# A change to a kernel

A Trainium2 kernel in raw Bass. Each change is traced through the code before it is run; then its result is given, and at the end why.

## The inputs

From the reference program:

~~~python
D_MODEL = 1024
BATCH = 1
SEQ = 512
DEPTH = 1
EPS = 1e-6
D_FF = 2816
MLA_HEADS = 8
QK_NOPE = 64
QK_ROPE = 32
V_DIM = 64
Q_LORA = 384
KV_LORA = 256
ROPE_THETA = 10000.0
DIL_PATTERNS = ((128, 1), (512, 4), (2048, 16))
DIL_GROUPS = len(DIL_PATTERNS)
DIL_HEADS_PER_GROUP = 8
DIL_HEADS = DIL_GROUPS * DIL_HEADS_PER_GROUP
DIL_HEAD_DIM = 64
MAX_DIL = max(r for _, r in DIL_PATTERNS)
NUM_BUCKETS = 32
MAX_DISTANCE = 2048
BLK = 128
MLA_WIDTH = MLA_HEADS * V_DIM
DIL_WIDTH = DIL_HEADS_PER_GROUP * DIL_HEAD_DIM
IN_SIZES = (Q_LORA, KV_LORA, QK_ROPE,
            DIL_HEADS * DIL_HEAD_DIM, DIL_HEADS * DIL_HEAD_DIM, DIL_HEADS * DIL_HEAD_DIM,
            D_MODEL, D_MODEL)
D_IN = int(sum(IN_SIZES))
IN_OFFSETS = tuple(int(v) for v in np.cumsum(IN_SIZES)[:-1])
NEG_INF = -1e30
kernel_name = "hybrid_mla_dilated_gated_macaron"
_drawn_inputs = setup_inputs
def setup_inputs(seed: int = 0) -> dict:
    key = jax.random.key(seed)
    ks = jax.random.split(key, 24)
    def w(k, shape, fan_in):
        return jax.random.normal(k, shape, jnp.float32) * (fan_in ** -0.5)
    def gain(k, shape):
        return 1.0 + 0.02 * jax.random.normal(k, shape, jnp.float32)
    x = jax.random.normal(ks[0], (BATCH, SEQ, D_MODEL), jnp.float32)
    offset = jax.random.randint(ks[1], (BATCH, 1), 0, 4096, dtype=jnp.int32)
    positions = offset + jnp.arange(SEQ, dtype=jnp.int32)[None, :]
    L = DEPTH
    return {
        "x": x,
        "positions": positions,
        "rel_bias": 0.5 * jax.random.normal(ks[2], (NUM_BUCKETS, DIL_HEADS), jnp.float32),
        "norm_final": gain(ks[3], (D_MODEL,)),
        "ffn1_norm": gain(ks[4], (L, D_MODEL)),
        "ffn1_w_gate": w(ks[5], (L, D_MODEL, D_FF), D_MODEL),
        "ffn1_w_up": w(ks[6], (L, D_MODEL, D_FF), D_MODEL),
        "ffn1_w_down": w(ks[7], (L, D_FF, D_MODEL), D_FF),
        "mix_norm": gain(ks[8], (L, D_MODEL)),
        "w_in": w(ks[9], (L, D_MODEL, D_IN), D_MODEL),
        "b_gate": 0.01 * jax.random.normal(ks[10], (L, 2 * D_MODEL), jnp.float32),
        "q_norm": gain(ks[11], (L, Q_LORA)),
        "w_uq": w(ks[12], (L, Q_LORA, MLA_HEADS * (QK_NOPE + QK_ROPE)), Q_LORA),
        "kv_norm": gain(ks[13], (L, KV_LORA)),
        "w_ukv": w(ks[14], (L, KV_LORA, MLA_HEADS * (QK_NOPE + V_DIM)), KV_LORA),
        "w_br_mla": w(ks[15], (L, MLA_WIDTH, D_MODEL), MLA_WIDTH),
        "w_br_dil": w(ks[16], (L, DIL_WIDTH, D_MODEL), DIL_WIDTH),
        "w_out": w(ks[17], (L, D_MODEL, D_MODEL), D_MODEL),
        "ffn2_norm": gain(ks[18], (L, D_MODEL)),
        "ffn2_w_gate": w(ks[19], (L, D_MODEL, D_FF), D_MODEL),
        "ffn2_w_up": w(ks[20], (L, D_MODEL, D_FF), D_MODEL),
        "ffn2_w_down": w(ks[21], (L, D_FF, D_MODEL), D_FF),
    }
def setup_inputs(seed=0):
    import zlib
    import numpy as np
    out = dict(_drawn_inputs(seed))
    spreads = {}
    factors = {'norm_final': 8.997,
     'ffn1_norm': 6.653,
     'mix_norm': 8.0,
     'b_gate': 64.0,
     'q_norm': 8.0,
     'kv_norm': 8.0,
     'ffn2_norm': 20.25}
    for name, (base, spread) in spreads.items():
        noise = np.random.default_rng([zlib.crc32(name.encode()), seed]).standard_normal(out[name].shape)
        drawn = base * np.exp(spread * noise) if base else spread * noise
        out[name] = __import__('jax').numpy.asarray(drawn.astype(out[name].dtype))
    for name, factor in factors.items():
        out[name] = (out[name] * factor).astype(out[name].dtype)
    return out
~~~

## The kernel

This version passes the check below. Parts that the changes do not touch are left out, as marked.

~~~python
import math
from contextlib import ExitStack
import concourse.bass as bass
import numpy as np
from concourse import mybir
F32 = mybir.dt.float32
F32R = mybir.dt.float32r
I32 = mybir.dt.int32
ALU = mybir.AluOpType
ACT = mybir.ActivationFunctionType
AX = mybir.AxisListType
P = 128
SEQ = 512
BLOCKS = SEQ // P
D_MODEL = 1024
KM = D_MODEL // P
D_FF = 2816
KF = D_FF // P
EPS = 1e-6
MLA_HEADS, QK_NOPE, QK_ROPE, V_DIM = 8, 64, 32, 64
QK_DIM = QK_NOPE + QK_ROPE
Q_LORA, KV_LORA = 384, 256
KQ, KKV = Q_LORA // P, KV_LORA // P
ROPE_THETA = 10000.0
GROUPS, GROUP_HEADS, HEAD_DIM = 3, 8, 64
PAIRS = GROUP_HEADS // 2
DIL_QKV = GROUPS * GROUP_HEADS * HEAD_DIM
NUM_BUCKETS, MAX_DISTANCE = 32, 2048
STRIDES = (1, 4, 16)
NEG_INF = -1e30
MLA_SCALE = QK_DIM ** -0.5
DIL_SCALE = HEAD_DIM ** -0.5
# ... lines 33 to 39 left out
TWO_PI = _few_bits(2 * math.pi, 9, 4)
IN_KV = Q_LORA
IN_ROPE = IN_KV + KV_LORA
IN_Q = IN_ROPE + QK_ROPE
IN_K = IN_Q + DIL_QKV
IN_V = IN_K + DIL_QKV
IN_GATES = IN_V + DIL_QKV
TILES = 8
HALF = TILES // 2
RAW, SPLIT = 4, 2
DOWN_PARTS = ((0, 8), (8, 15), (15, 22))
LORA_TILES = KQ + KKV
WARM_UP = 6
UP_BANKS = 4
UP_SAFE = 3
PIECES = {}
CHUNKS = {}
# ... lines 57 to 67 left out
def first_chunk(h):
    return CHUNKS["mla"] + 3 * h
def gate_chunk(h):
    return CHUNKS["mla"] + 3 * h + 5
LATENTS = (KQ, KQ + 1, 0, 1, 2, None)
C_IDENT, C_ONES, C_EXPAND, C_FOLD = 0, P, 2 * P, 2 * P + SEQ
C_MOD = C_FOLD + SEQ
C_DIV = C_MOD + BLOCKS
C_CAUSAL = C_DIV + BLOCKS
C_FREQ = C_CAUSAL + P
C_TURN, C_PHASE, C_SIGN, C_EPS = C_FREQ + 1, C_FREQ + 2, C_FREQ + 3, C_FREQ + 4
C_END = C_FREQ + 5
G_FFN1, G_MIX, G_FFN2, G_FINAL, G_Q, G_KV = 0, KM, 2 * KM, 3 * KM, 4 * KM, 4 * KM + KQ
G_BIAS = G_KV + KKV
G_END = G_BIAS + 2 * KM
# ... lines 83 to 85 left out
COPIES = 16
DMA_SCRATCH = 8192
SMALL_AT, TILES_AT = (DMA_SCRATCH + 128) // 4, 16384 // 4
# ... lines 89 to 94 left out
def shape_constants():
    c = np.zeros((P, C_END), np.float32)
    p = np.arange(P)
    j = np.arange(SEQ)
    c[:, C_IDENT:C_IDENT + P] = np.eye(P)
    c[:, C_ONES:C_ONES + P] = 1.0
    c[:, C_EXPAND:C_EXPAND + SEQ] = p[:, None] == j[None, :] // 4
    c[:, C_MOD:C_MOD + BLOCKS] = p[:, None] % 4 == np.arange(4)
    c[:, C_FOLD:C_FOLD + SEQ] = p[:, None] == (4 * (j % P) + j // P)[None, :] % P
    c[:, C_DIV:C_DIV + BLOCKS] = p[:, None] // 32 == np.arange(4)
    c[:, C_CAUSAL:C_CAUSAL + P] = np.where(p[None, :] <= p[:, None], 0.0, NEG_INF)
    freq = 1.0 / ROPE_THETA ** (np.arange(0, QK_ROPE, 2, dtype=np.float32) / np.float32(QK_ROPE))
    for row in range(QK_NOPE, P):
        c[row, C_FREQ] = freq.astype(np.float32)[row % 16]
        cosine = row < QK_DIM
        c[row, C_TURN] = 0.25 if cosine else 0.0
        c[row, C_PHASE] = math.pi / 2 if cosine else 0.0
        c[row, C_SIGN] = -1.0 if QK_DIM <= row < QK_DIM + 16 else 1.0
    c[:, C_EPS] = EPS
    onehot = np.zeros((NUM_BUCKETS, T5_END), np.float32)
    mask = np.full((GROUP_HEADS, T5_END), NEG_INF, np.float32)
    for g, stride in enumerate(STRIDES):
        apart = (T5_LEN[g] + 1) // 2 + (P // 2 if g == 0 else 0) - 1 - np.arange(T5_LEN[g])
        unit = 4 if g == 2 else 1
        ok = (apart >= 0) & (apart <= P) & (apart % unit == 0)
        bucket = t5_bucket(np.maximum(apart, 0) // unit * stride)
        at = T5_AT[g] + np.arange(T5_LEN[g])
        onehot[bucket[ok], at[ok]] = 1.0
        mask[:, at[ok]] = 0.0
    return c, onehot, mask
def decoder_layer(nc, x_t, positions, rel_bias, gains_in, tables, onehot_in, mask_in, ffn, w_latent, w_lora_up,
# ... lines 126 to 128 left out
    def sb(name, shape, dt=F32):
        return ctx.enter_context(nc.sbuf_tensor(name, shape, dt))
    def shared(name, shape, dt=F32):
        manager = nc.sbuf_tensor(name, shape, dt)
        held.append(manager)
        return manager.__enter__()
    def give_back(n):
        for _ in range(n):
            held.pop().__exit__(None, None, None)
    def sem(name):
        return ctx.enter_context(nc.semaphore(name))
    with ctx:
        const = sb("const", [P, C_END])
# ... lines 142 to 145 left out
        neg_top = sb("neg_top", [P, 4 * BLOCKS])
        total = sb("total", [P, 4 * BLOCKS])
        mla_stats = sb("mla_stats", [P, 4, BLOCKS])
        small = sum(-(-n // 8) * 8 for n in (C_END, G_END, 2 * KM, 2 * GROUPS * 2 * 2 * BLOCKS, GROUPS * 4 * BLOCKS,
                                              4 * BLOCKS, 4 * BLOCKS, 4 * BLOCKS))
        sb("pad", [P, TILES_AT - SMALL_AT - small])
        x = sb("x", [P, KM, SEQ])
        act_hi = sb("act_hi", [P, KM, SEQ], F32R)
        act_lo = sb("act_lo", [P, KM, SEQ], F32R)
        raw = sb("raw", [P, RAW, TILES * P])
        w_hi = sb("w_hi", [P, SPLIT, TILES * P], F32R)
        w_lo = sb("w_lo", [P, SPLIT, TILES * P], F32R)
        rstd = sb("rstd", [P, SEQ])
        sumsq = sb("sumsq", [P, SEQ])
        square = sb("square", [P, SEQ])
        work = sb("work", [P, 4, SEQ])
        rope = sb("rope", [P, SEQ])
        first_squares = (square[:, :], work[:, 1, :])
        ident = const[:, C_IDENT:C_IDENT + P]
        ones = const[:, C_ONES:C_ONES + P]
        causal = const[:, C_CAUSAL:C_CAUSAL + P]
        exchanged = work[:, 3, 0:6 * 4 * 2 * BLOCKS]
        hid_hi = shared("hid_hi", [P, KF, SEQ], F32R)
        hid_lo = shared("hid_lo", [P, KF, SEQ], F32R)
        give_back(2)
        shared("hid_head", [P, KF + KF // 2, SEQ])
        position_i = shared("position_i", [P, SEQ], I32)
        turns = shared("turns", [P, SEQ])
        t5_onehot = shared("t5_onehot", [NUM_BUCKETS, T5_END])
        t5_mask = shared("t5_mask", [GROUP_HEADS, T5_END])
        t5_row = shared("t5_row", [GROUP_HEADS, T5_END])
        t5_rel = shared("t5_rel", [NUM_BUCKETS, GROUPS * GROUP_HEADS])
        give_back(7)
        mixed = shared("mixed", [P, 2 * PAIRS, SEQ])
        gates = shared("gates", [P, 2 * KM, SEQ])
        probs_t = shared("probs_t", [P, 2, SEQ])
# ... lines 182 to 208 left out
        bank = [ctx.enter_context(nc.psum_tensor(f"bank{i}", [P, SEQ], F32)) for i in range(8)]
        raw_loaded = [sem(f"raw_loaded{i}") for i in range(RAW)]
        hi_ready, lo_ready = sem("hi_ready"), sem("lo_ready")
        piece_done = sem("piece_done")
        inner_done, chunk_taken = sem("inner_done"), sem("chunk_taken")
        x_loaded = [sem(f"x_loaded{k}") for k in range(KM)]
        gains_loaded, scalars_loaded = sem("gains_loaded"), sem("scalars_loaded")
        zeros_ready, position_loaded = sem("zeros_ready"), sem("position_loaded")
        const_loaded, table_loaded = sem("const_loaded"), sem("table_loaded")
        act_rounded, act_split = sem("act_rounded"), sem("act_split")
        squared, sumsq_added = sem("squared"), sem("sumsq_added")
        norm_full, root_ready, rstd_ready = sem("norm_full"), sem("root_ready"), sem("rstd_ready")
        silu_ready, hid_rounded, hid_split = sem("silu_ready"), sem("hid_rounded"), sem("hid_split")
        angle_ready, rows_ready = sem("angle_ready"), sem("rows_ready")
        setup_act, setup_pe = sem("setup_act"), sem("setup_pe")
        skew_stored = sem("skew_stored")
        bias_loaded = [sem(f"bias_loaded{g}") for g in range(GROUPS)]
        own = sem("own")
# ... lines 227 to 238 left out
        def load(sp, s, d, source, tiles):
            if s >= RAW:
                sp.wait_ge(lo_ready, s + d - (RAW - 1))
            sp.dma_start(raw[:, s % RAW, 0:tiles * P], source).then_inc(raw_loaded[s % RAW], 16)
        def split_hi(act, s, d, tiles):
            act.wait_ge(raw_loaded[s % RAW], 16 * (s // RAW + 1) + 16 // RAW * d)
            if s >= SPLIT:
                act.wait_ge(piece_done, s + d - (SPLIT - 1))
            nc.scalar.activation(w_hi[:, s % SPLIT, 0:tiles * P], raw[:, s % RAW, 0:tiles * P],
                                 ACT.Copy).then_inc(hi_ready, 1)
        def split_lo(dve, s, d, tiles):
            dve.wait_ge(hi_ready, s + d + 1)
            nc.vector.tensor_tensor(w_lo[:, s % SPLIT, 0:tiles * P], raw[:, s % RAW, 0:tiles * P],
                                    w_hi[:, s % SPLIT, 0:tiles * P].bitcast(F32),
                                    ALU.subtract).then_inc(lo_ready, 1)
        def multiply(s, tiles, out, hi, lo, start=True, stop=True, before=None):
            last = None
            for k, t in enumerate(tiles):
                if before is not None:
                    before(k)
                a = w_hi[:, s % SPLIT, t * P:(t + 1) * P]
                b = w_lo[:, s % SPLIT, t * P:(t + 1) * P]
                first, end = start and k == 0, stop and k == len(tiles) - 1
                nc.tensor.matmul(out, a, hi(k), start=first, stop=False)
                nc.tensor.matmul(out, a, lo(k), start=False, stop=False)
                last = nc.tensor.matmul(out, b, hi(k), start=False, stop=end)
            return last
        def free_chunk(pe, c, banks=2):
            pe.wait_ge(chunk_taken, c + 1 - banks)
        block = ctx.enter_context(nc.Block())
        @block.sync
        def _(sp):
            def load_up_turn(f, turn, i):
                for q in range(4):
                    if f == 0 and turn == 0 and q < 2:
                        continue
                    source = ffn[f][0][bass.ds(4 * (turn + i) + q, 1)]
                    load(sp, PIECES[f"up{f + 1}"] + 4 * turn + q, 4 * i, source.rearrange("a p n -> p (a n)"), TILES)
            def load_down(f):
                with sp.Fori(0, KM // 4) as i:
                    for m in range(4):
                        row = ffn[f][1][bass.ds(4 * i + m, 1)].rearrange("a p n -> p (a n)")
                        for part, (a, b) in enumerate(DOWN_PARTS):
                            load(sp, PIECES[f"down{f + 1}"] + 3 * m + part, 12 * i, row[:, a * P:b * P], b - a)
            def load_ffn(f):
                load_up_turn(f, 0, 0)
                with sp.Fori(0, KF // 2 - 1) as i:
                    load_up_turn(f, 1, i)
                load_down(f)
            for k in range(KM):
                sp.dma_start(x[:, k, :], x_t[k]).then_inc(x_loaded[k], 16)
                if k in (0, HALF - 1):
                    load(sp, k // (HALF - 1), 0, ffn[0][0][k // (HALF - 1)], TILES)
            load_ffn(0)
            for q in range(6):
                load(sp, PIECES["latent"] + q, 0, w_latent[q], TILES)
            s = PIECES["mla"]
            load(sp, s, 0, w_lora_up[0], LORA_TILES)
            load(sp, s + 1, 0, w_mla_gates[0], TILES)
            with sp.Fori(0, PAIRS - 1) as i:
                for h in range(2):
                    up, gate = (w[bass.ds(2 * i + h + 1, 1)].rearrange("a p n -> p (a n)") for w in (w_lora_up, w_mla_gates))
                    load(sp, s + 2 + 2 * h, 4 * i, up, LORA_TILES)
                    load(sp, s + 3 + 2 * h, 4 * i, gate, TILES)
            load(sp, s + 2 * MLA_HEADS - 2, 0, w_lora_up[MLA_HEADS - 1], LORA_TILES)
            load(sp, s + 2 * MLA_HEADS - 1, 0, w_mla_gates[MLA_HEADS - 1], TILES)
            with sp.Fori(0, PAIRS) as i:
                for q in range(10):
                    load(sp, PIECES["dil"] + q, 12 * i, w_dil[bass.ds(i, 1), q].rearrange("a p n -> p (a n)"), TILES)
                last_gate = w_dil[bass.ds(i, 1), 10].rearrange("a p n -> p (a n)")
                for part in range(2):
                    load(sp, PIECES["dil"] + 10 + part, 12 * i, last_gate[:, part * HALF * P:(part + 1) * HALF * P], HALF)
            for phase, source in (("merge", w_branches), ("out", w_out)):
                with sp.Fori(0, KM // 4) as i:
                    for q in range(4):
                        load(sp, PIECES[phase] + q, 4 * i, source[bass.ds(4 * i + q, 1)].rearrange("a p n -> p (a n)"), TILES)
            load_ffn(1)
            for k in range(KM):
                sp.wait_ge(y_ready, k + 1)
                sp.dma_start(y_t[k], x[:, k, :]).then_inc(stored, 16)
            sp.wait_ge(stored, 16 * KM)
        @block.gpsimd
        def _(pool):
            pool.dma_start(position_i[QK_NOPE:P, :], positions.to_broadcast([P - QK_NOPE, SEQ])).then_inc(position_loaded, 16)
            pool.dma_start(const[:, 0:C_FREQ], tables[:, 0:C_FREQ]).then_inc(const_loaded, 16)
            pool.dma_start(t5_onehot[:, :], onehot_in).then_inc(table_loaded, 16)
            pool.dma_start(t5_mask[:, :], mask_in).then_inc(table_loaded, 16)
            pool.dma_start(t5_rel[:, :], rel_bias).then_inc(table_loaded, 16)
            pool.wait_ge(rows_ready, 1)
            row = t5_row[:, :].rearrange("h (a n) -> h a n", a=1).to_broadcast([GROUP_HEADS, COPIES, T5_END])
            pool.dma_start(skew.rearrange("c h n -> h c n"), row).then_inc(skew_stored, 16)
            pool.wait_ge(skew_stored, 16)
            pool.wait_ge(piece_done, PIECES["mla"] + 2 * MLA_HEADS - 1)
            for g, width in enumerate((2 * P, P, P)):
                for first in range(0, P, COPIES):
                    source = bass.AP(skew.tensor, T5_AT[g] + P - 1 - first,
                                     [[GROUP_HEADS * T5_END - 1, COPIES], [T5_END, GROUP_HEADS], [1, width]])
                    rows = slice(first, first + COPIES)
                    table = bias0[rows, :, :] if g == 0 else bias12[rows, g - 1, :, :]
                    pool.dma_start(table, source).then_inc(bias_loaded[g], 16)
        @block.tensor
        def _(pe):
            def norm(k, source, out):
                pe.wait_ge(const_loaded, 16)
                pe.wait_ge(sumsq_added, k)
                nc.tensor.matmul(out, ones, source, start=True, stop=True).then_inc(norm_full, 1)
            def up_turn(f, turn, i, first=False):
                for q in range(4):
                    s = PIECES[f"up{f + 1}"] + 4 * turn + q
                    half = q % 2
                    c = CHUNKS[f"up{f + 1}"] + 4 * turn + q - half
                    gate, up = bank[c % UP_BANKS][:, :], bank[(c + 1) % UP_BANKS][:, :]
                    if half == 0 and c >= UP_BANKS:
                        free_chunk(pe, c + 1 + 4 * i, UP_BANKS)
                    pe.wait_ge(lo_ready, s + 4 * i + 1)
                    for k in range(HALF):
                        row = HALF * half + k
                        if first and q < 2:
                            pe.wait_ge(act_split, (0, 2 * KM + KQ + KKV)[f] + row + 1)
                        if first and f == 0 and q == 2 and k == 2:
                            norm(KM, sumsq[:, :], bank[7][:, :])
                        for w, moving in ((w_hi, act_hi), (w_hi, act_lo), (w_lo, act_hi)):
                            for out, tile in ((gate, k), (up, HALF + k)):
                                last = nc.tensor.matmul(out, w[:, s % SPLIT, tile * P:(tile + 1) * P], moving[:, row, :],
                                                        start=row == 0 and w is w_hi and moving is act_hi,
                                                        stop=row == KM - 1 and w is w_lo)
                    last.then_inc(piece_done, 1)
                    if first and f and q == 0:
                        norm(3 * KM + KQ + KKV, sumsq[:, :], bank[7][:, :])
                    if first and f == 0 and q == 2:
                        pe.wait_ge(table_loaded, 48)
                        for g in range(GROUPS):
                            last = nc.tensor.matmul(bank[4 + g][0:GROUP_HEADS, 0:T5_LEN[g]],
                                                    t5_rel[:, g * GROUP_HEADS:(g + 1) * GROUP_HEADS],
                                                    t5_onehot[:, T5_AT[g]:T5_AT[g] + T5_LEN[g]], start=True, stop=True)
                        last.then_inc(setup_pe, 1)
            def down_turn(f, turn, i):
                for m in range(4):
                    c = CHUNKS[f"down{f + 1}"] + 4 * turn + m
                    free_chunk(pe, c + 4 * i)
                    for part, (a, b) in enumerate(DOWN_PARTS):
                        s = PIECES[f"down{f + 1}"] + 12 * turn + 3 * m + part
                        pe.wait_ge(lo_ready, s + 12 * i + 1)
                        pe.wait_ge(hid_split, KF * f + b)
                        multiply(s, range(b - a), bank[c % 2][:, :], lambda k: hid_hi[:, a + k, :],
                                 lambda k: hid_lo[:, a + k, :], start=part == 0, stop=part == 2).then_inc(piece_done, 1)
            def ffn_products(f):
                up_turn(f, 0, 0, first=True)
                with pe.Fori(0, KF // 2 - 1) as i:
                    up_turn(f, 1, i)
                with pe.Fori(0, 2) as i:
                    down_turn(f, 0, i)
            def project(s, d, c, bank_of, before=None):
                free_chunk(pe, c)
                pe.wait_ge(lo_ready, s + d + 1)
                multiply(s, range(TILES), bank_of, lambda k: act_hi[:, k, :], lambda k: act_lo[:, k, :],
                         before=before).then_inc(piece_done, 1)
            pe.wait_ge(zeros_ready, 1)
            for _ in range(WARM_UP):
                nc.tensor.matmul(bank[7][:, :], work[:, 0, 0:P], work[:, 0, :], start=True, stop=True)
# ... lines 399 to 611 left out
            with pe.Fori(0, KM // 4) as i:
                for q in range(4):
                    s, c = PIECES["out"] + q, CHUNKS["out"] + q
                    free_chunk(pe, c + 4 * i)
                    pe.wait_ge(lo_ready, s + 4 * i + 1)
                    multiply(s, range(TILES), bank[c % 2][:, :], lambda k: merged_hi[:, k, :], lambda k: merged_lo[:, k, :],
                             before=(lambda k: pe.wait_ge(merged_split, k + 1)) if q == 0 else None).then_inc(piece_done, 1)
            ffn_products(1)
            pe.wait_ge(sumsq_added, 4 * KM + KQ + KKV - 1)
            nc.tensor.matmul(bank[7][:, :], ones, sumsq[:, :], start=True, stop=False)
            pe.wait_ge(squared, 4 * KM + KQ + KKV)
            nc.tensor.matmul(bank[7][:, :], ones, square[:, :], start=False, stop=True).then_inc(norm_full, 1)
        @block.scalar
        def _(act):
            act.dma_start(gains[:, :], gains_in).then_inc(gains_loaded, 16)
            act.dma_start(const[:, C_FREQ:C_END], tables[:, C_FREQ:C_END]).then_inc(scalars_loaded, 16)
            def round_scaled(source, gain, hi):
                act.wait_ge(gains_loaded, 16)
                nc.scalar.activation(hi, source, ACT.Copy, scale=gain).then_inc(act_rounded, 1)
            def round_chunk(k, source, gain, hi):
                if hi is not None:
                    round_scaled(source, gain, hi)
                act.wait_ge(gains_loaded, 16)
                if not isinstance(k, int) or k:
                    act.wait_ge(sumsq_added, k)
                nc.scalar.activation(square[:, :], source, ACT.Square).then_inc(squared, 1)
            def root(n, sums, features, out):
                act.wait_ge(scalars_loaded, 16)
                act.wait_ge(norm_full, n + 1)
                nc.scalar.activation(out, sums, ACT.Sqrt, bias=const[:, C_EPS:C_EPS + 1],
                                     scale=1.0 / features).then_inc(root_ready, 1)
            def up_turn(f, turn, i, first=False, last=False):
                for j in range(2):
                    s = PIECES[f"up{f + 1}"] + 4 * turn + 2 * j
                    c = CHUNKS[f"up{f + 1}"] + 4 * turn + 2 * j
                    if first and j == 0:
                        if f:
                            split_hi(act, s + 1, 0, TILES)
                            split_hi(act, s + 2, 0, TILES)
                        root((0, 4)[f], bank[7][:, :], D_MODEL, square[:, :])
                    else:
                        split_hi(act, s + 2, 4 * i, TILES)
                    if not (last and j):
                        split_hi(act, s + 3, 4 * i, TILES)
                    act.wait_ge(chunk_taken, c + 4 * i + 1)
                    nc.scalar.activation(work[:, 1, :], work[:, 0, :], ACT.Silu).then_inc(silu_ready, 1)
                    act.wait_ge(chunk_taken, c + 4 * i + 2)
                    nc.scalar.activation(hid_hi[:, bass.ds(2 * i + 2 * turn + j, 1), :],
                                         work[:, 3:4, :], ACT.Copy).then_inc(hid_rounded, 1)
            def down_turn(f, turn, i, gain, final):
                for m in range(4):
                    for part in range(3):
                        s = PIECES[f"down{f + 1}"] + 12 * turn + 3 * m + part
                        if not (final and m == 3 and part == 2):
                            following = DOWN_PARTS[(part + 1) % 3]
                            split_hi(act, s + 1, 12 * i, following[1] - following[0])
                    act.wait_ge(chunk_taken, CHUNKS[f"down{f + 1}"] + 4 * turn + m + 4 * i + 1)
                    k = 4 * turn + m
                    chunk = bass.ds(4 * i + k, 1)
                    before = (KM, 3 * KM + KQ + KKV)[f]
                    if final and m == 2:
                        nc.scalar.activation(mla_stats[:, 0, 0:1], const[:, C_EPS:C_EPS + 1], ACT.Sqrt)
                    if gain is None:
                        round_chunk(4 * i + k + before, x[:, chunk, :], None, None)
                    else:
                        round_chunk(4 * i + k + before, x[:, chunk, :], gains[:, bass.ds(4 * i + k + gain, 1)],
                                    act_hi[:, chunk, :])
            for k in range(KM):
                act.wait_ge(x_loaded[k], 16)
                round_scaled(x[:, k, :], gains[:, G_FFN1 + k:G_FFN1 + k + 1], act_hi[:, k, :])
                if k in (0, HALF - 1):
                    split_hi(act, k // (HALF - 1), 0, TILES)
            for k in range(KM):
                if k >= 2:
                    act.wait_ge(sumsq_added, k - 1)
                nc.scalar.activation(first_squares[k % 2], x[:, k, :], ACT.Square).then_inc(squared, 1)
                if k == 3:
                    split_hi(act, 2, 0, TILES)
            nc.scalar.mul(half_bias[:, :], gains[:, G_BIAS:G_BIAS + 2 * KM], 0.5).then_inc(setup_act, 1)
            up_turn(0, 0, 0, first=True)
            with act.Fori(0, KF // 2 - 2) as i:
# ... lines 693 to 695 left out
            nc.scalar.activation(rope[QK_NOPE:P, :], rope[QK_NOPE:P, :], ACT.Sin,
                                 scale=const[QK_NOPE:P, C_SIGN:C_SIGN + 1]).then_inc(setup_act, 1)
            with act.Fori(0, 2) as i:
                down_turn(0, 0, i, G_MIX, False)
# ... lines 700 to 830 left out
        def _(dve):
            count = {"before": 0, "turn": 0, "earlier": 0, "per": 0}
            def one():
                count["turn"] += 1
                return 1
            def so_far():
                return count["before"] + count["turn"] + count["earlier"]
# ... lines 838 to 842 left out
            def split_scaled(k, source, gain, hi, lo):
                dve.wait_ge(act_rounded, k + 1)
                nc.vector.scalar_tensor_tensor(out=lo, in0=source, scalar=gain, in1=hi.bitcast(F32),
                                               op0=ALU.mult, op1=ALU.subtract).then_inc(act_split, 1)
# ... lines 847 to 855 left out
            def reciprocal_root(n, root, out):
                dve.wait_ge(root_ready, n + 1)
                nc.vector.reciprocal(out, root).then_inc(rstd_ready, 1)
                dve.wait_ge(rstd_ready, n + 1)
            def rotation_angles(q):
                rows = slice(QK_NOPE, P)
                a, n = rope[rows, :], turns[rows, :]
                def less_turns(part):
                    dve.wait_ge(own, so_far())
                    nc.vector.scalar_tensor_tensor(out=a, in0=n, scalar=-part, in1=a, op0=ALU.mult,
                                                   op1=ALU.add).then_inc(own, one())
                if q == 0:
                    dve.wait_ge(position_loaded, 16)
                    dve.wait_ge(scalars_loaded, 16)
                    nc.vector.tensor_copy(n, position_i[rows, :]).then_inc(own, one())
                    dve.wait_ge(own, so_far())
                    nc.vector.tensor_scalar(a, n, const[rows, C_FREQ:C_FREQ + 1], None, ALU.mult).then_inc(own, one())
                elif q == 1:
                    dve.wait_ge(own, so_far())
                    nc.vector.tensor_scalar(n, a, 1.0 / (2 * math.pi), const[rows, C_TURN:C_TURN + 1],
                                            ALU.mult, ALU.add).then_inc(own, one())
                    for magic in (1.5 * 2 ** 23, -1.5 * 2 ** 23):
                        dve.wait_ge(own, so_far())
                        nc.vector.tensor_scalar(n, n, magic, None, ALU.add).then_inc(own, one())
                elif q == 2:
                    for part in TWO_PI:
                        less_turns(part)
                else:
                    dve.wait_ge(own, so_far())
                    nc.vector.tensor_scalar(a, a, const[rows, C_PHASE:C_PHASE + 1], None, ALU.add).then_inc(own, one())
                    dve.wait_ge(own, so_far())
                    nc.vector.tensor_scalar(a, a, 3.1415925, -3.1415925, ALU.min, ALU.max).then_inc(angle_ready, 1)
# ... lines 888 to 894 left out
            def up_turn(f, turn, i, first=False, rotate=False, last=False):
                for j in range(2):
                    s = PIECES[f"up{f + 1}"] + 4 * turn + 2 * j
                    c = CHUNKS[f"up{f + 1}"] + 4 * turn + 2 * j
                    hidden = KF * f + 2 * turn + j
                    if first and j == 0:
                        if f:
                            split_lo(dve, s + 1, 0, TILES)
                            split_lo(dve, s + 2, 0, TILES)
                        reciprocal_root((0, 4)[f], square[:, :], rstd[:, :])
                    else:
                        split_lo(dve, s + 2, 4 * i, TILES)
                    if rotate:
                        rotation_angles(2 * j)
                    dve.wait_ge(piece_done, s + 4 * i + 2)
                    nc.vector.tensor_tensor(work[:, 0, :], bank[c % UP_BANKS][:, :], rstd[:, :], ALU.mult).then_inc(chunk_taken, 1)
                    if not (last and j):
                        split_lo(dve, s + 3, 4 * i, TILES)
                    dve.wait_ge(silu_ready, hidden + 2 * i + 1)
                    nc.vector.tensor_tensor(work[:, 2, :], work[:, 1, :], rstd[:, :], ALU.mult).then_inc(own, one())
                    dve.wait_ge(own, so_far())
                    nc.vector.tensor_tensor(work[:, 3, :], bank[(c + 1) % UP_BANKS][:, :], work[:, 2, :], ALU.mult).then_inc(chunk_taken, 1)
                    chunk = bass.ds(2 * i + 2 * turn + j, 1)
                    dve.wait_ge(chunk_taken, c + 4 * i + 2)
                    dve.wait_ge(hid_rounded, hidden + 2 * i + 1)
                    nc.vector.tensor_tensor(hid_lo[:, chunk, :], work[:, 3:4, :], hid_hi[:, chunk, :].bitcast(F32),
                                            ALU.subtract).then_inc(hid_split, 1)
                    if rotate:
                        rotation_angles(2 * j + 1)
                        if j:
                            bias_rows()
            def down_turn(f, turn, i, gain, final):
                for m in range(4):
                    for part in range(3):
                        s = PIECES[f"down{f + 1}"] + 12 * turn + 3 * m + part
                        if not (final and m == 3 and part == 2):
                            following = DOWN_PARTS[(part + 1) % 3]
                            split_lo(dve, s + 1, 12 * i, following[1] - following[0])
                    c = CHUNKS[f"down{f + 1}"] + 4 * turn + m
                    k = 4 * turn + m
                    chunk = bass.ds(4 * i + k, 1)
                    dve.wait_ge(piece_done, s + 12 * i + 1)
                    nc.vector.scalar_tensor_tensor(out=x[:, chunk, :], in0=bank[c % 2][:, :].rearrange("p (a n) -> p a n", a=1),
                                                   scalar=0.5, in1=x[:, chunk, :],
                                                   op0=ALU.mult, op1=ALU.add).then_inc(chunk_taken, 1)
                    dve.wait_ge(chunk_taken, c + 4 * i + 1)
                    before = (KM, 3 * KM + KQ + KKV)[f]
                    hi, lo, g = None, None, None
                    if gain is not None:
                        hi, lo, g = act_hi[:, chunk, :], act_lo[:, chunk, :], gains[:, bass.ds(4 * i + k + gain, 1)]
                    if not (final and m == 3):
                        split_chunk(4 * i + k + before, x[:, chunk, :], g, hi, lo, sumsq[:, :], False)
            def clear_sums():
                nc.vector.memset(sumsq[:, :], 0.0).then_inc(own, one())
                dve.wait_ge(own, so_far())
            def gate_take(p, parity, before):
                dve.wait_ge(piece_done, p)
                if before is not None:
                    dve.wait_ge(gate_ready, before)
                nc.vector.tensor_tensor(work[:, 0, :], bank[parity][:, :], rstd[:, :], ALU.mult).then_inc(chunk_taken, 1)
            nc.vector.memset(work[:, 0, :], 0.0).then_inc(zeros_ready, 1)
            for k in range(KM):
                split_scaled(k, x[:, k, :], gains[:, G_FFN1 + k:G_FFN1 + k + 1], act_hi[:, k, :], act_lo[:, k, :])
                if k in (0, HALF - 1):
                    split_lo(dve, k // (HALF - 1), 0, TILES)
            for k in range(KM):
                dve.wait_ge(squared, k + 1)
                if k == 0:
                    nc.vector.tensor_copy(sumsq[:, :], first_squares[0]).then_inc(sumsq_added, 1)
                else:
                    dve.wait_ge(sumsq_added, k)
                    nc.vector.tensor_tensor(sumsq[:, :], sumsq[:, :], first_squares[k % 2], ALU.add).then_inc(sumsq_added, 1)
                if k == 3:
                    split_lo(dve, 2, 0, TILES)
            up_turn(0, 0, 0, first=True)
            up_turn(0, 1, 0, rotate=True)
            with dve.Fori(0, UP_SAFE) as i:
# ... lines 972 to 1253 left out
def _tiles(w):
    k, n = w.shape
    return w.reshape(k // P, P, n // P, P).transpose(2, 1, 0, 3).reshape(n // P, P, k)
def _swapped(w):
    half = QK_ROPE // 2
    return np.concatenate([w, w[:, half:], w[:, :half]], axis=1)
def kernel(**inputs):
    import concourse.bacc as bacc
    from concourse.bass_utils import run_bass_kernel_spmd
    given = {k: np.asarray(v) for k, v in inputs.items()}
    arrays = {}
    def put(name, a):
        arrays[name] = np.ascontiguousarray(a)
    put("x_t", given["x"][0].T.reshape(KM, P, SEQ))
# ... lines 1268 to 1272 left out
    for name, a in zip(("tables", "onehot", "t5_masks"), shape_constants()):
        put(name, a)
    for f in ("ffn1", "ffn2"):
        gate, up = (_tiles(given[f"{f}_w_{w}"][0]).reshape(KF, P, 2, HALF * P) for w in ("gate", "up"))
        put(f"{f}_up", np.concatenate([gate, up], axis=3).transpose(0, 2, 1, 3).reshape(2 * KF, P, TILES * P))
        put(f"{f}_down", _tiles(given[f"{f}_w_down"][0]))
    w_in = given["w_in"][0]
    rotary = _swapped(w_in[:, IN_ROPE:IN_Q])
# ... lines 1281 to 1296 left out
        rows.append(np.concatenate([_tiles(query)[0], up_kv[h]], axis=1))
# ... lines 1298 to 1301 left out
    a = {n: nc.dram_tensor("in_" + n, v.shape, mybir.dt.from_np(v.dtype), kind="ExternalInput").ap() for n, v in arrays.items()}
    skew = nc.dram_tensor("skew", (COPIES, GROUP_HEADS, T5_END), F32, kind="Internal").ap()
    y_t = nc.dram_tensor("y_t", (KM, P, SEQ), F32, kind="ExternalOutput").ap()
    ffn = [[a[f"{f}_{w}"] for w in ("up", "down")] for f in ("ffn1", "ffn2")]
# ... lines 1306 to 1311 left out
~~~

## The check

Each version is built for the chip and then run in the instruction-level simulator with its race detector on. The run must end, and the outputs must be finite and agree with the reference within bounds. A version can fail by a data race, a semaphore race, a deadlock, NaN or inf, wrong values, a read of memory that it has not written, or a refusal by the build. The simulator fills memory that was never written with NaN and refuses most reads of bytes that still belong to an earlier tile.

## Change 1, to the kernel above

~~~diff
--- before.py
+++ after.py
@@ -49,7 +49,7 @@
 RAW, SPLIT = 4, 2
 DOWN_PARTS = ((0, 8), (8, 15), (15, 22))
 LORA_TILES = KQ + KKV
-WARM_UP = 6
+WARM_UP = 3
 UP_BANKS = 4
 UP_SAFE = 3
 PIECES = {}
@@ -146,8 +146,10 @@
         neg_top = sb("neg_top", [P, 4 * BLOCKS])
         total = sb("total", [P, 4 * BLOCKS])
         mla_stats = sb("mla_stats", [P, 4, BLOCKS])
+        token_root = sb("token_root", [P, 2 * BLOCKS])
+        token_rstd = sb("token_rstd", [P, 2 * BLOCKS])
         small = sum(-(-n // 8) * 8 for n in (C_END, G_END, 2 * KM, 2 * GROUPS * 2 * 2 * BLOCKS, GROUPS * 4 * BLOCKS,
-                                              4 * BLOCKS, 4 * BLOCKS, 4 * BLOCKS))
+                                              4 * BLOCKS, 4 * BLOCKS, 4 * BLOCKS, 2 * BLOCKS, 2 * BLOCKS))
         sb("pad", [P, TILES_AT - SMALL_AT - small])
         x = sb("x", [P, KM, SEQ])
         act_hi = sb("act_hi", [P, KM, SEQ], F32R)
@@ -160,7 +162,6 @@
         square = sb("square", [P, SEQ])
         work = sb("work", [P, 4, SEQ])
         rope = sb("rope", [P, SEQ])
-        first_squares = (square[:, :], work[:, 1, :])
         ident = const[:, C_IDENT:C_IDENT + P]
         ones = const[:, C_ONES:C_ONES + P]
         causal = const[:, C_CAUSAL:C_CAUSAL + P]
@@ -168,14 +169,16 @@
         hid_hi = shared("hid_hi", [P, KF, SEQ], F32R)
         hid_lo = shared("hid_lo", [P, KF, SEQ], F32R)
         give_back(2)
-        shared("hid_head", [P, KF + KF // 2, SEQ])
+        first_squares = shared("first_squares", [P, HALF, 2 * SEQ])
+        pair_sum = shared("pair_sum", [P, 2 * SEQ])
+        shared("hid_head", [P, KF + KF // 2 - 2 * HALF - 2, SEQ])
         position_i = shared("position_i", [P, SEQ], I32)
         turns = shared("turns", [P, SEQ])
         t5_onehot = shared("t5_onehot", [NUM_BUCKETS, T5_END])
         t5_mask = shared("t5_mask", [GROUP_HEADS, T5_END])
         t5_row = shared("t5_row", [GROUP_HEADS, T5_END])
         t5_rel = shared("t5_rel", [NUM_BUCKETS, GROUPS * GROUP_HEADS])
-        give_back(7)
+        give_back(9)
         mixed = shared("mixed", [P, 2 * PAIRS, SEQ])
         gates = shared("gates", [P, 2 * KM, SEQ])
         probs_t = shared("probs_t", [P, 2, SEQ])
@@ -218,6 +221,9 @@
         act_rounded, act_split = sem("act_rounded"), sem("act_split")
         squared, sumsq_added = sem("squared"), sem("sumsq_added")
         norm_full, root_ready, rstd_ready = sem("norm_full"), sem("root_ready"), sem("rstd_ready")
+        rstd_spread = sem("rstd_spread")
+        half_loaded, half_hi, half_lo = sem("half_loaded"), sem("half_hi"), sem("half_lo")
+        pair_added = sem("pair_added")
         silu_ready, hid_rounded, hid_split = sem("silu_ready"), sem("hid_rounded"), sem("hid_split")
         angle_ready, rows_ready = sem("angle_ready"), sem("rows_ready")
         setup_act, setup_pe = sem("setup_act"), sem("setup_pe")
@@ -285,10 +291,19 @@
                 with sp.Fori(0, KF // 2 - 1) as i:
                     load_up_turn(f, 1, i)
                 load_down(f)
-            for k in range(KM):
+            def load_x(k):
                 sp.dma_start(x[:, k, :], x_t[k]).then_inc(x_loaded[k], 16)
-                if k in (0, HALF - 1):
-                    load(sp, k // (HALF - 1), 0, ffn[0][0][k // (HALF - 1)], TILES)
+            load_x(0)
+            sp.dma_start(raw[:, 0, 0:HALF * P], ffn[0][0][0][:, 0:HALF * P]).then_inc(half_loaded, 16)
+            load_x(1)
+            sp.dma_start(raw[:, 0, HALF * P:TILES * P], ffn[0][0][0][:, HALF * P:TILES * P]).then_inc(raw_loaded[0], 16)
+            load_x(2)
+            load_x(3)
+            sp.wait_ge(x_loaded[0], 16)
+            load(sp, 1, 0, ffn[0][0][1], TILES)
+            for k in range(HALF, KM):
+                sp.wait_ge(x_loaded[k - 3], 16)
+                load_x(k)
             load_ffn(0)
             for q in range(6):
                 load(sp, PIECES["latent"] + q, 0, w_latent[q], TILES)
@@ -319,8 +334,9 @@
             sp.wait_ge(stored, 16 * KM)
         @block.gpsimd
         def _(pool):
+            pool.wait_ge(x_loaded[HALF], 16)
+            pool.dma_start(const[:, 0:C_FREQ], tables[:, 0:C_FREQ]).then_inc(const_loaded, 16)
             pool.dma_start(position_i[QK_NOPE:P, :], positions.to_broadcast([P - QK_NOPE, SEQ])).then_inc(position_loaded, 16)
-            pool.dma_start(const[:, 0:C_FREQ], tables[:, 0:C_FREQ]).then_inc(const_loaded, 16)
             pool.dma_start(t5_onehot[:, :], onehot_in).then_inc(table_loaded, 16)
             pool.dma_start(t5_mask[:, :], mask_in).then_inc(table_loaded, 16)
             pool.dma_start(t5_rel[:, :], rel_bias).then_inc(table_loaded, 16)
@@ -342,6 +358,17 @@
                 pe.wait_ge(const_loaded, 16)
                 pe.wait_ge(sumsq_added, k)
                 nc.tensor.matmul(out, ones, source, start=True, stop=True).then_inc(norm_full, 1)
+            def token_sums(source, out, start=True, stop=True):
+                for b in range(BLOCKS):
+                    last = nc.tensor.matmul(out[:, b:b + 1], source[:, b * P:(b + 1) * P], ones[:, 0:1],
+                                            start=start and b == 0, stop=stop, skip_group_check=True)
+                return last
+            def spread(n, source, out):
+                pe.wait_ge(rstd_ready, n + 1)
+                for b in range(BLOCKS):
+                    last = nc.tensor.matmul(out[:, b * P:(b + 1) * P], source[:, b:b + 1].to_broadcast([P, P]), ident,
+                                            start=True, stop=True, skip_group_check=True)
+                last.then_inc(rstd_spread, 1)
             def up_turn(f, turn, i, first=False):
                 for q in range(4):
                     s = PIECES[f"up{f + 1}"] + 4 * turn + q
@@ -350,15 +377,24 @@
                     gate, up = bank[c % UP_BANKS][:, :], bank[(c + 1) % UP_BANKS][:, :]
                     if half == 0 and c >= UP_BANKS:
                         free_chunk(pe, c + 1 + 4 * i, UP_BANKS)
-                    pe.wait_ge(lo_ready, s + 4 * i + 1)
+                    if first and f == 0 and q == 0:
+                        pe.wait_ge(half_lo, 1)
+                    else:
+                        pe.wait_ge(lo_ready, s + 4 * i + 1)
                     for k in range(HALF):
                         row = HALF * half + k
+                        if first and f == 0 and q == 0 and k == HALF // 2:
+                            pe.wait_ge(lo_ready, 1)
                         if first and q < 2:
                             pe.wait_ge(act_split, (0, 2 * KM + KQ + KKV)[f] + row + 1)
-                        if first and f == 0 and q == 2 and k == 2:
-                            norm(KM, sumsq[:, :], bank[7][:, :])
+                        if first and f == 0 and q == 2 and k == 1:
+                            pe.wait_ge(const_loaded, 16)
+                            pe.wait_ge(sumsq_added, KM)
+                            token_sums(sumsq, bank[7]).then_inc(norm_full, 1)
+                        if first and f == 0 and q == 3 and k == 0:
+                            spread(0, token_rstd, bank[7])
                         for w, moving in ((w_hi, act_hi), (w_hi, act_lo), (w_lo, act_hi)):
-                            for out, tile in ((gate, k), (up, HALF + k)):
+                            for out, tile in ((gate, 2 * k), (up, 2 * k + 1)):
                                 last = nc.tensor.matmul(out, w[:, s % SPLIT, tile * P:(tile + 1) * P], moving[:, row, :],
                                                         start=row == 0 and w is w_hi and moving is act_hi,
                                                         stop=row == KM - 1 and w is w_lo)
@@ -375,12 +411,12 @@
             def down_turn(f, turn, i):
                 for m in range(4):
                     c = CHUNKS[f"down{f + 1}"] + 4 * turn + m
-                    free_chunk(pe, c + 4 * i)
+                    free_chunk(pe, c + 4 * i, UP_BANKS)
                     for part, (a, b) in enumerate(DOWN_PARTS):
                         s = PIECES[f"down{f + 1}"] + 12 * turn + 3 * m + part
                         pe.wait_ge(lo_ready, s + 12 * i + 1)
                         pe.wait_ge(hid_split, KF * f + b)
-                        multiply(s, range(b - a), bank[c % 2][:, :], lambda k: hid_hi[:, a + k, :],
+                        multiply(s, range(b - a), bank[c % UP_BANKS][:, :], lambda k: hid_hi[:, a + k, :],
                                  lambda k: hid_lo[:, a + k, :], start=part == 0, stop=part == 2).then_inc(piece_done, 1)
             def ffn_products(f):
                 up_turn(f, 0, 0, first=True)
@@ -625,6 +661,8 @@
         def _(act):
             act.dma_start(gains[:, :], gains_in).then_inc(gains_loaded, 16)
             act.dma_start(const[:, C_FREQ:C_END], tables[:, C_FREQ:C_END]).then_inc(scalars_loaded, 16)
+            act.wait_ge(zeros_ready, 1)
+            nc.scalar.activation(mla_stats[:, 0, 0:1], work[:, 0, 0:1], ACT.Sqrt)
             def round_scaled(source, gain, hi):
                 act.wait_ge(gains_loaded, 16)
                 nc.scalar.activation(hi, source, ACT.Copy, scale=gain).then_inc(act_rounded, 1)
@@ -648,7 +686,9 @@
                         if f:
                             split_hi(act, s + 1, 0, TILES)
                             split_hi(act, s + 2, 0, TILES)
-                        root((0, 4)[f], bank[7][:, :], D_MODEL, square[:, :])
+                            root(4, bank[7][:, :], D_MODEL, square[:, :])
+                        else:
+                            root(0, bank[7][:, 0:BLOCKS], D_MODEL, token_root[:, 0:BLOCKS])
                     else:
                         split_hi(act, s + 2, 4 * i, TILES)
                     if not (last and j):
@@ -676,17 +716,26 @@
                     else:
                         round_chunk(4 * i + k + before, x[:, chunk, :], gains[:, bass.ds(4 * i + k + gain, 1)],
                                     act_hi[:, chunk, :])
+            def square_pair(j):
+                nc.scalar.activation(first_squares[:, j, :].rearrange("p (a n) -> p a n", a=2), x[:, 2 * j:2 * j + 2, :],
+                                     ACT.Square).then_inc(squared, 2)
             for k in range(KM):
                 act.wait_ge(x_loaded[k], 16)
                 round_scaled(x[:, k, :], gains[:, G_FFN1 + k:G_FFN1 + k + 1], act_hi[:, k, :])
-                if k in (0, HALF - 1):
-                    split_hi(act, k // (HALF - 1), 0, TILES)
-            for k in range(KM):
-                if k >= 2:
-                    act.wait_ge(sumsq_added, k - 1)
-                nc.scalar.activation(first_squares[k % 2], x[:, k, :], ACT.Square).then_inc(squared, 1)
-                if k == 3:
-                    split_hi(act, 2, 0, TILES)
+                if k == 0:
+                    act.wait_ge(half_loaded, 16)
+                    nc.scalar.activation(w_hi[:, 0, 0:HALF * P], raw[:, 0, 0:HALF * P], ACT.Copy).then_inc(half_hi, 1)
+                elif k == 1:
+                    act.wait_ge(raw_loaded[0], 16)
+                    nc.scalar.activation(w_hi[:, 0, HALF * P:TILES * P], raw[:, 0, HALF * P:TILES * P],
+                                         ACT.Copy).then_inc(hi_ready, 1)
+                elif k == 3:
+                    split_hi(act, 1, 0, TILES)
+                elif k in (5, 7):
+                    square_pair((k - 5) // 2)
+            split_hi(act, 2, 0, TILES)
+            square_pair(2)
+            square_pair(3)
             nc.scalar.mul(half_bias[:, :], gains[:, G_BIAS:G_BIAS + 2 * KM], 0.5).then_inc(setup_act, 1)
             up_turn(0, 0, 0, first=True)
             with act.Fori(0, KF // 2 - 2) as i:
@@ -901,14 +950,19 @@
                         if f:
                             split_lo(dve, s + 1, 0, TILES)
                             split_lo(dve, s + 2, 0, TILES)
-                        reciprocal_root((0, 4)[f], square[:, :], rstd[:, :])
+                            reciprocal_root(4, square[:, :], rstd[:, :])
+                        else:
+                            reciprocal_root(0, token_root[:, 0:BLOCKS], token_rstd[:, 0:BLOCKS])
+                            split_lo(dve, s + 3, 0, TILES)
+                            dve.wait_ge(rstd_spread, 1)
+                            nc.vector.tensor_copy(rstd[:, :], bank[7][:, :])
                     else:
                         split_lo(dve, s + 2, 4 * i, TILES)
                     if rotate:
                         rotation_angles(2 * j)
                     dve.wait_ge(piece_done, s + 4 * i + 2)
                     nc.vector.tensor_tensor(work[:, 0, :], bank[c % UP_BANKS][:, :], rstd[:, :], ALU.mult).then_inc(chunk_taken, 1)
-                    if not (last and j):
+                    if not (last and j) and not (first and f == 0 and j == 0):
                         split_lo(dve, s + 3, 4 * i, TILES)
                     dve.wait_ge(silu_ready, hidden + 2 * i + 1)
                     nc.vector.tensor_tensor(work[:, 2, :], work[:, 1, :], rstd[:, :], ALU.mult).then_inc(own, one())
@@ -934,7 +988,7 @@
                     k = 4 * turn + m
                     chunk = bass.ds(4 * i + k, 1)
                     dve.wait_ge(piece_done, s + 12 * i + 1)
-                    nc.vector.scalar_tensor_tensor(out=x[:, chunk, :], in0=bank[c % 2][:, :].rearrange("p (a n) -> p a n", a=1),
+                    nc.vector.scalar_tensor_tensor(out=x[:, chunk, :], in0=bank[c % UP_BANKS][:, :].rearrange("p (a n) -> p a n", a=1),
                                                    scalar=0.5, in1=x[:, chunk, :],
                                                    op0=ALU.mult, op1=ALU.add).then_inc(chunk_taken, 1)
                     dve.wait_ge(chunk_taken, c + 4 * i + 1)
@@ -955,17 +1009,25 @@
             nc.vector.memset(work[:, 0, :], 0.0).then_inc(zeros_ready, 1)
             for k in range(KM):
                 split_scaled(k, x[:, k, :], gains[:, G_FFN1 + k:G_FFN1 + k + 1], act_hi[:, k, :], act_lo[:, k, :])
-                if k in (0, HALF - 1):
-                    split_lo(dve, k // (HALF - 1), 0, TILES)
-            for k in range(KM):
-                dve.wait_ge(squared, k + 1)
                 if k == 0:
-                    nc.vector.tensor_copy(sumsq[:, :], first_squares[0]).then_inc(sumsq_added, 1)
-                else:
-                    dve.wait_ge(sumsq_added, k)
-                    nc.vector.tensor_tensor(sumsq[:, :], sumsq[:, :], first_squares[k % 2], ALU.add).then_inc(sumsq_added, 1)
-                if k == 3:
-                    split_lo(dve, 2, 0, TILES)
+                    dve.wait_ge(half_hi, 1)
+                    nc.vector.tensor_tensor(w_lo[:, 0, 0:HALF * P], raw[:, 0, 0:HALF * P],
+                                            w_hi[:, 0, 0:HALF * P].bitcast(F32), ALU.subtract).then_inc(half_lo, 1)
+                elif k == 1:
+                    dve.wait_ge(hi_ready, 1)
+                    nc.vector.tensor_tensor(w_lo[:, 0, HALF * P:TILES * P], raw[:, 0, HALF * P:TILES * P],
+                                            w_hi[:, 0, HALF * P:TILES * P].bitcast(F32), ALU.subtract).then_inc(lo_ready, 1)
+                elif k == 3:
+                    split_lo(dve, 1, 0, TILES)
+            dve.wait_ge(squared, 4)
+            nc.vector.tensor_tensor(pair_sum[:, :], first_squares[:, 0, :], first_squares[:, 1, :], ALU.add).then_inc(pair_added, 1)
+            split_lo(dve, 2, 0, TILES)
+            for j in (2, 3):
+                dve.wait_ge(squared, 2 * j + 2)
+                dve.wait_ge(pair_added, j - 1)
+                nc.vector.tensor_tensor(pair_sum[:, :], pair_sum[:, :], first_squares[:, j, :], ALU.add).then_inc(pair_added, 1)
+            dve.wait_ge(pair_added, 3)
+            nc.vector.tensor_tensor(sumsq[:, :], pair_sum[:, 0:SEQ], pair_sum[:, SEQ:2 * SEQ], ALU.add).then_inc(sumsq_added, KM)
             up_turn(0, 0, 0, first=True)
             up_turn(0, 1, 0, rotate=True)
             with dve.Fori(0, UP_SAFE) as i:
@@ -1273,8 +1335,8 @@
     for name, a in zip(("tables", "onehot", "t5_masks"), shape_constants()):
         put(name, a)
     for f in ("ffn1", "ffn2"):
-        gate, up = (_tiles(given[f"{f}_w_{w}"][0]).reshape(KF, P, 2, HALF * P) for w in ("gate", "up"))
-        put(f"{f}_up", np.concatenate([gate, up], axis=3).transpose(0, 2, 1, 3).reshape(2 * KF, P, TILES * P))
+        gate, up = (_tiles(given[f"{f}_w_{w}"][0]).reshape(KF, P, 2, HALF, 1, P) for w in ("gate", "up"))
+        put(f"{f}_up", np.concatenate([gate, up], axis=4).transpose(0, 2, 1, 3, 4, 5).reshape(2 * KF, P, TILES * P))
         put(f"{f}_down", _tiles(given[f"{f}_w_down"][0]))
     w_in = given["w_in"][0]
     rotary = _swapped(w_in[:, IN_ROPE:IN_Q])
~~~

### Trace

1. The diff, in order.
- `WARM_UP` falls from 6 to 3 (bank 7).
- New `token_root` and `token_rstd`; `small` grows, so `pad` shrinks.
- `first_squares` and the new `pair_sum` become shared buffers over the start of `hid_hi`; `hid_head` shrinks; `give_back(9)`.
- New semaphores: `rstd_spread`, `half_loaded`, `half_hi`, `half_lo`, `pair_added`.
- SP: x loads and piece 0 are reordered, with piece 0 in two halves of raw slot 0.
- Pool waits for `x_loaded[HALF]` and loads the constants first.
- PE: `token_sums` and `spread` on bank 7, half-piece waits, gate/up tiles interleaved.
- Down products use `bank[c % UP_BANKS]` with `free_chunk(..., UP_BANKS)`, on PE and DVE.
- ACT: an early Sqrt into `mla_stats`, a token-wise `root`, `square_pair`, split halves.
- DVE: a token-wise reciprocal, piece 3 split early, `rstd` copied from bank 7, pair sums.
- Host: ffn up weights repacked.

2. Space. The small tensors round to 1424+56+16+96+48+16+16+16 = 1688 floats, now 1704 with two more 8-float tensors. `TILES_AT - SMALL_AT` is 4096-2080 = 2016, so `pad` is 312 floats and the later addresses stay put. In the shared region, `first_squares` takes 4·1024 floats (8 rows of 512), `pair_sum` 2 rows, `hid_head` 33-10 = 23 rows: still 33 rows. `position_i` keeps its place. Nine tensors are held and nine given back.

3. Does a hidden-chunk write overtake reads of `first_squares`? ACT writes `hid_hi` row 0 after `chunk_taken` 2. That follows DVE work after the `sumsq` add, whose `sumsq_added` feeds PE's `norm_full`. The pair reads precede that add on DVE. Closed.

4. Piece 0. The first half lands with `half_loaded` 16, the second with `raw_loaded[0]` 16. ACT rounds columns 0:512 at k=0 (`half_hi`) and 512:1024 at k=1 (`hi_ready` 1). DVE follows with `half_lo` 1 and `lo_ready` 1. PE begins on `half_lo` 1; rows k=0,1 use tiles 0..3, exactly the first half, and k=2 waits for `lo_ready` 1. Piece 4 reuses raw slot 0 after `lo_ready` 1 and expects `raw_loaded[0]` at 32, consistent with one 16 from piece 0.

5. Repacking: gate and up become (KF,P,2,4,1,P), joined on axis 4 to (KF,P,2,4,2,P), transposed to (KF,2,P,4,2,P). Tile 2k is gate and 2k+1 is up, as PE reads them.

6. Could the first turn deadlock? SP loads x 0..3 and pieces 0 and 1 with waits only on earlier x. Pool waits for `x_loaded[4]`, which SP issues after `x_loaded[1]`. ACT's `split_hi(2)` needs `piece_done` 1; PE reaches that with `act_split` 4 and `lo_ready` 1. Then `squared` goes 2, 4, 6, 8; DVE waits at 4, 6, 8, with `pair_added` at 1, 2, 3. `sumsq_added` reaches 8, its old total. PE q=2 needs `lo_ready` 3 and `sumsq_added` 8, then raises `norm_full`. ACT's root gives `root_ready` 1, DVE gives `rstd_ready` 1. ACT's `split_hi(3)` needs `piece_done` 2; DVE's `split_lo(3)` gives `lo_ready` 4; PE q=3 then runs `spread`, giving `rstd_spread` 1. No cycle.

7. Increments of 2 and 8 on compute semaphores: the Trainium skill's overview gives compute semaphores as incrementing by 1, but states no refusal of a larger amount. This stays a minor doubt.

8. `token_sums`: the stationary is a [128,128] block of `sumsq`, the moving operand `ones[:, 0:1]`, the output one column. Only b=0 starts, clearing bank 7's bits; columns 1..3 then overwrite. `spread`: stationary[k,m] = rstd[k], times the identity, gives out[m,n] = rstd[n]. Each block's `start=True` clears bits, not data, per the Trainium skill's PSUM page. ACT's read of bank 7 is behind `root_ready`, then `rstd_ready`, so `spread` does not overtake it. Columns 0:4 of the token tensors are written before being read.

9. Down banks: `CHUNKS` values partly lie in lines left out, but up already placed chunk c in bank c%4. The new wait is `chunk_taken >= c-3`, so chunk c-4, the bank's last user, has been taken. A later two-bank chunk c waits for c-1, meaning all chunks up to c-2 are taken; a chunk c-1 has the other parity and a different bank. Uses of banks 2 and 3 inside left-out lines cannot be judged.

10. The early Sqrt reads `work[:, 0, 0:1]` after `zeros_ready` 1, with all of that row written by the memset. DVE's next write of `work[:, 0]` comes long after later ACT increments, and ACT is a FIFO. Closed.

11. The `rstd` replacement. Formerly `reciprocal_root` wrote `rstd` with `.then_inc(rstd_ready, 1)` and then ran `dve.wait_ge(rstd_ready, n + 1)`. Now that wait guards only `token_rstd`. The write of `rstd` is `nc.vector.tensor_copy(rstd[:, :], bank[7][:, :])`, with no increment. What orders it before the next reader?
- `rotate` is false in the first turn.
- The next wait is `dve.wait_ge(piece_done, s + 4 * i + 2)`, i.e. `piece_done` 2 with s=0.
- PE raised it at the end of q=1, before `spread` in q=3, so it is already met and PE did not depend on the copy.
- The next datapath instruction is `tensor_tensor(work[:, 0, :], bank[0], rstd[:, :], ALU.mult)`, which reads all of `rstd`.

12. Can queue order on DVE close this? The Trainium skill's Vector engine page says the DRAIN does not make a same-engine read-after-write safe: with no semaphore and no intervening DVE operation, the tail of a tile just written was measured stale. Here no operation intervenes and no semaphore is raised. The other printed dependent DVE pairs carry a wait. So two accesses to `rstd`, a write and a read, have nothing between them, on every schedule.

13. Weighing. Loads, packing, PSUM sums and the wait chain hold in the printed lines. The missing completion wait after the copy into `rstd` is certain and met in the very first hidden chunk. Larger increments and unseen users of banks 2 and 3 are only possible faults. The forecast is a data race on `rstd`.

Verdict before the run: it fails with a data race (chance of passing: 9 in 100).

### Result

The version failed with a data race.

~~~text
RaceCondition: Single-core race (core 0)
READ(rstd) without proper synchronization with prior op WRITE(rstd) which is DVE instruction #20, but this READ is only synchronized with DVE instructions through #19.
Prior Instruction I-4995 : DVE TensorCopy wait:S[rstd_spread]>=1 out=[dt.float32@rstd_set:[[512, 128], [1, 512]]] in=[dt.float32@bank7_set:[[512, 128], [1, 512]]] 
Current Instruction I-4997 : DVE TensorTensor wait:S[piece_done]>=2 out=[dt.float32@work_set:[[2048, 128], [1, 512]]] in=[dt.float32@bank0_set:[[512, 128], [1, 512]], dt.float32@rstd_set:[[512, 128], [1, 512]]] op=AluOpType.mult  update:S[chunk_taken]++1
~~~

## Trying a fix

Steps 11 and 12 found it: DVE instruction #20, I-4995, is the `tensor_copy` into `rstd`; the reader I-4997 waits only for `piece_done` 2 and is covered through #19. The copy needs its own completion increment and a wait; `pair_added`, whose uses are all printed, can carry both.

~~~diff
--- before.py
+++ after.py
@@ -956,5 +956,6 @@
                             split_lo(dve, s + 3, 0, TILES)
                             dve.wait_ge(rstd_spread, 1)
-                            nc.vector.tensor_copy(rstd[:, :], bank[7][:, :])
+                            nc.vector.tensor_copy(rstd[:, :], bank[7][:, :]).then_inc(pair_added, 1)
+                            dve.wait_ge(pair_added, 4)
                     else:
                         split_lo(dve, s + 2, 4 * i, TILES)
~~~

The three pair additions leave `pair_added` at 3, and DVE has waited for that, so 4 can only mean that the copy into `rstd` has completed. No other engine uses this semaphore and no `own` count moves, so no later total changes and no cycle arises. What remains is a fault hidden behind the first: the down products now use banks 2 and 3, whose other users are partly in left-out lines. Chance of passing: 87 in 100.

The patched version passed the check.

The pass confirms that the copy into `rstd` lacked a completion wait and that `pair_added` at 4 supplies it. The patch cures the fault and keeps the whole change. The possible fault in the forecast, in the banks of the down products, did not show in this check; the patched version was not run on a chip.

## Why change 1 failed

The rule, applied by the race detector and given by the Trainium skill's Vector engine page, is that a same-engine read on VectorE needs more than queue order after the write it depends on.

Before the change, `reciprocal_root` wrote `rstd` itself, with `.then_inc(rstd_ready, 1)` and a wait on that semaphore.

On a chip. The stale reads measured on trn2 were of a `[P,1]` operand and of the tail of a tile just written; this fp32 pair, whose read covers the whole row, was not run on a chip, so whether it reads stale data there is not known.

The trace in hindsight. The forecast before the run was right. Steps 11 and 12 decided it, and both hold.

The pass of the patched version shows that, in the simulator, the increments of 2 and `KM` doubted in step 7 are accepted and the four-bank down products left open in step 9 raise no error. Neither result settles the chip.

Step 9, and the zero bases that steps 3, 6 and 11 use for chunks and pieces, rest on left-out definitions; the message confirms `piece_done` at 2.

To carry over. When a change replaces the last writer of a buffer with a new instruction on the same VectorE queue, check that some wait still covers the new write's completion before the first read that depends on it. Here the wait stayed on the intermediate `token_rstd`, while the copy into `rstd` had none.
